# A change to a kernel

A Trainium2 kernel in raw Bass. Each change is traced through the code before it is run; then its result is given, and at the end why.

## The inputs

From the reference program:

~~~python
D_MODEL = 1024
BATCH = 1
SEQ = 256
DEPTH = 2
GRID_W = 64
CTX_LEN = 256
N_MIXERS = 2
EPS = 1e-6
HY_SHORT_K = 3
HY_EMB_BANDS = 16
HY_EMB_DIM = 1 + 2 * HY_EMB_BANDS
HY_FILTER_HIDDEN = 64
HY_INNER_MLPS = 2
HY_DECAY_TARGET = 1e-2
HY_FAST_DECAY_PCT = 0.3
HY_SLOW_DECAY_PCT = 1.5
MLA_HEADS = D_MODEL // 128
MLA_NOPE = 128
MLA_ROPE = 64
MLA_QK = MLA_NOPE + MLA_ROPE
MLA_V = 128
MLA_Q_LORA = 384
MLA_KV_LORA = 256
ROPE_BASE = 10000.0
Q_BLOCK = 128
SOFTMAX_SCALE = MLA_QK ** -0.5
N_EXPERTS = 16
N_GROUPS = 4
EXPERTS_PER_GROUP = N_EXPERTS // N_GROUPS
TOPK_GROUPS = 1
TOP_K = 2
D_EXPERT = 512
D_SHARED = 512
kernel_name = "hybrid_hyena_mla_grouped_moe_dit"
F32 = jnp.float32
~~~

The reference program's inputs, by name, type and shape:

~~~text
x: float32 [1, 256, 1024]
c: float32 [1, 1024]
ctx: float32 [1, 256, 1024]
c_ctx: float32 [1024]
ada_w: float32 [2, 1024, 6144]
ada_b: float32 [2, 6144]
norm_mix_g: float32 [2, 1024]
norm_ffn_g: float32 [2, 1024]
hy_in_w: float32 [1, 1024, 3072]
hy_in_b: float32 [1, 3072]
hy_conv_w: float32 [1, 3, 3072]
hy_conv_b: float32 [1, 3072]
hy_f_w1: float32 [1, 33, 64]
hy_f_b1: float32 [1, 64]
hy_f_w2: float32 [1, 2, 64, 64]
hy_f_b2: float32 [1, 2, 64]
hy_f_w3: float32 [1, 64, 2048]
hy_sin_freq: float32 [1, 64]
hy_f_bias: float32 [1, 1024]
hy_out_w: float32 [1, 1024, 1024]
hy_out_b: float32 [1, 1024]
mla_wq_down: float32 [1, 1024, 384]
mla_q_norm_g: float32 [1, 384]
mla_wq_up: float32 [1, 384, 1536]
mla_wkv_down: float32 [1, 1024, 320]
mla_kv_norm_g: float32 [1, 256]
mla_wkv_up: float32 [1, 256, 2048]
mla_q_head_g: float32 [1, 192]
mla_k_head_g: float32 [1, 192]
mla_wo: float32 [1, 1024, 1024]
router_w: float32 [1024, 16]
router_bias: float32 [16]
exp_w1: float32 [2, 16, 1024, 512]
exp_w3: float32 [2, 16, 1024, 512]
exp_w2: float32 [2, 16, 512, 1024]
sh_w1: float32 [2, 1024, 512]
sh_w3: float32 [2, 1024, 512]
sh_w2: float32 [2, 512, 1024]
~~~

## The kernel

This version passes the check below. Parts that the changes do not touch are left out, as marked.

~~~python
from contextlib import ExitStack
import numpy as np
import concourse.bass as bass
from concourse import mybir
ACT = mybir.ActivationFunctionType
ALU = mybir.AluOpType
AX = mybir.AxisListType
F32 = mybir.dt.float32
I32 = mybir.dt.int32
P = 128
D = 1024
DC = D // P
SEQ = 256
TILES = 2 * SEQ // P
LAT_TILES = SEQ // P
DEPTH = 2
EPS = 1e-6
N_MOD = 6
SHIFT1, SCALE1, GATE1, SHIFT2, SCALE2, GATE2 = range(N_MOD)
HID = 64
# ... lines 21 to 38 left out
SLOTS = 6
# ... lines 40 to 81 left out
class Link:
    def __init__(self, eng, sem):
        self.eng, self.sem, self.n, self.off = eng, sem, 0, 0
    def __call__(self, ins):
        self.n += 1
        ins.then_inc(self.sem, 1)
        self.eng.wait_ge(self.sem, self.off + self.n)
# ... lines 89 to 93 left out
def build(nc, a, out):
    with ExitStack() as ctx:
# ... lines 96 to 101 left out
        mod_d = dram("mod_rows", [DEPTH, 2, N_MOD * D])
# ... lines 103 to 106 left out
        blk = sb("blocks", 5 * 4096)
        dft_t = sb("dft", 2048)
# ... lines 109 to 116 left out
        def B(block, at, words):
            return blk[:, block * 4096 + at:block * 4096 + at + words]
# ... lines 119 to 140 left out
        mod_cols = sm(32).rearrange("p (k s c) -> p k s c", k=2, s=2)
        gain_col = sm(DC)
# ... lines 143 to 157 left out
        w_loaded = [sem(f"w_loaded{s}") for s in range(SLOTS)]
        w_loaded_in = [sem(f"w_loaded_in{u}") for u in range(2)]
        w_used = [sem(f"w_used{s}") for s in range(SLOTS)]
        names = """phase link_dve link_act ld_const ld_cond ld_x ld_hy ld_filt ld_taps ld_dft ld_rows ld_rows2 ld_lat ld_cols
            silu_c hy_turned f_pre f_arg f_sin f_w3 f_h f_k f_kdone
            ad_done ad_ready ad_ld0 ad_ld1 ad_st0 ad_st1
            n_ssq n_var n_std n_h n_T n_hT n_st0 n_st1
            ip_pm ip_z ip_u ip_c ip_vg ip_vt ip_ve
            cv_x cv_y cv_xfree cv_inv cv_yt op_y op_x
            l_down l_ssq l_var l_std l_lat l_T l_TT l_up l_hssq l_hvar l_hstd l_hn l_v l_hr l_HT l_hevac
            a_s a_m a_p a_pn a_pT a_PT a_o a_ot pool_st ordered""".split()
        S = {n: sem(n) for n in names}
        once = {n: sem(n) for n in "logits aff sel pos hot idxp idx eid rw ld ga0 ga1 comb".split()}
        moe_names = "h13 silu hid hT hidT y yev xT xTe xg0 xg1 cur yst".split()
        e_loaded = [[sem(f"expert_loaded{s}_{l}") for s in range(SLOTS)] for l in range(DEPTH)]
        e_used = [[sem(f"expert_used{s}_{l}") for s in range(SLOTS)] for l in range(DEPTH)]
        M = [once | {n: sem(f"{n}_{l}") for n in moe_names} for l in range(DEPTH)]
        loads, landed = [0] * SLOTS, [0] * SLOTS
        W, LANDED = {}, {}
        before_experts = []
        def book(name, s, times=1, own_sem=False):
# ... lines 179 to 195 stand in the diff
            before_experts.append([n + 1 for n in loads])
        book_moe(0)
        for name, s in (("wqd", 3), ("wkvd", 4), ("wkvu", 5), ("wqu0", 0), ("wqu1", 1), ("wo0", 2), ("wo1", 3)):
            book(name, s)
# ... lines 200 to 204 left out
        def freed(ins, name):
            ins.then_inc(w_used[W[name][0]], 1)
        def looped_pairs(eng, l):
            eng.wait_ge(M[l]["eid"], l + 1)
# ... lines 209 to 221 stand in the diff
        f_own = slot(5)
        f_rn, f_bias = f_own[:, 0:D], f_own[:, D:2 * D]
        f_pos, f_arg, f_n = (f_own[:, 2 * D + 256 * k:2 * D + 256 * (k + 1)] for k in range(3))
        f_h = [f_own[:, 2 * D + 256 * (3 + k):2 * D + 256 * (4 + k)] for k in range(3)]
        f_w1, f_par = f_own[:, 3584:3584 + HID], f_own[:, 3584 + 3 * HID:3584 + 3 * HID + 4]
        f_w2 = [f_own[:, 3584 + HID * (1 + k):3584 + HID * (2 + k)] for k in range(2)]
        f_hfb = B(1, 0, 4096).rearrange("p (t n) -> p t n", t=2)
        f_mag = B(2, 0, 4096).rearrange("p (t n) -> p t n", t=2)
# ... lines 230 to 235 left out
        vgtok = B(2, 0, 4096).rearrange("p (t d) -> p t d", d=D)
# ... lines 237 to 270 left out
        mla_g = dft_t[:, 768:768 + 2 * QK]
        mla_pe = [dft_t[:, 1152 + k * ROPE:1152 + (k + 1) * ROPE] for k in range(2)]
        o_gate = dft_t[:, 768:1792]
        hssq, hvar, hstd, hrstd = (dft_t[:, 1792 + 8 * k:1800 + 8 * k] for k in range(4))
        a_nm, a_sum = dft_t[:, 1824:1828], dft_t[:, 1828:1832]
# ... lines 276 to 279 left out
        def mod_row(l, stream, k):
            return mod_d[l, stream:stream + 1, k * D:(k + 1) * D].partition_broadcast(P)
        def row(ap):
            return ap.rearrange("(o n) -> o n", o=1).partition_broadcast(P)
        block = ctx.enter_context(nc.Block())
        ended = {}
# ... lines 286 to 292 stand in the diff
                s, n = W[name]
                sp.wait_ge(w_used[s], n + 1 + i)
                dst = slot(s, dst_words)
                if shape:
                    dst = dst.rearrange(shape[0], **shape[1])
                sp.dma_start(dst, src).then_inc(w_loaded[s], 16)
            def ada(l, q):
                return a["ada_w"][l, :, bass.ds(q * 512, 512)].rearrange("(p c) n -> p c n", c=DC)
            k8 = ("p (c n) -> p c n", {"c": DC})
            sp.dma_start(cst[:, :], a["c_small"]).then_inc(S["ld_const"], 16)
            for s, v in enumerate((a["c"][0], a["c_ctx"])):
                sp.dma_start(cT[:, 8 * s:8 * s + 8], v.rearrange("(p c) -> p c", c=DC)).then_inc(S["ld_cond"], 16)
            dma = sp.dma_start
            dma(f_pos[0:EMB, :], a["c_pos"]).then_inc(S["ld_filt"], 16)
            dma(f_w1[0:EMB, :], a["hy_f_w1"][0]).then_inc(S["ld_filt"], 16)
            dma(f_par[0:HID, 0:1], a["hy_f_b1"][0].rearrange("(n o) -> n o", o=1)).then_inc(S["ld_filt"], 16)
            dma(f_par[0:HID, 3:4], a["hy_sin_freq"][0].rearrange("(n o) -> n o", o=1)).then_inc(S["ld_filt"], 16)
            for k in range(2):
                dma(f_w2[k][0:HID, :], a["hy_f_w2"][0, k]).then_inc(S["ld_filt"], 16)
                dma(f_par[0:HID, 1 + k:2 + k], a["hy_f_b2"][0, k].rearrange("(n o) -> n o", o=1)
                    ).then_inc(S["ld_filt"], 16)
            for q, (w, k) in enumerate((("hy_in_b", 24), ("hy_conv_w", 72), ("hy_conv_b", 24))):
                at = (0, 24, 96)[q]
# ... lines 316 to 335 stand in the diff
                    sp.wait_ge(w_used[s], n + 1 + i)
                    src = a["hy_in_w"][0].rearrange("(p c) (q m n) -> p c q m n", c=DC, q=3, n=P)
                    dst = slot(s, 3072).rearrange("p (q c n) -> p q c n", q=3, c=DC)
# ... lines 339 to 347 stand in the diff
            def experts(l):
                up = "(p c) n -> p c n"
                load(f"sh1_{l}", 4096, a["sh_w1"][l].rearrange(up, c=DC), 0, k8)
                load(f"sh3_{l}", 4096, a["sh_w3"][l].rearrange(up, c=DC), 0, k8)
                load(f"sh2_{l}", 4096, a["sh_w2"][l].rearrange(up, c=FC), 0, ("p (c n) -> p c n", {"c": FC}))
                pairs = looped_pairs(sp, l)
                def tile_weights(j, b, i=None):
                    e = sp.value_load(eid_i[0:1, bass.ds(j, 1)], min_val=0, max_val=E - 1)
                    for k, (w, c) in enumerate(((1, DC), (3, DC), (2, FC))):
                        s = 3 * b + k
                        if i is None:
                            sp.wait_ge(w_used[s], before_experts[l][s])
                        else:
                            sp.wait_ge(e_used[l][s], i + 1)
                        src = a[f"exp_w{w}"][l, bass.ds(e, 1), :, :].rearrange("o (p c) n -> p (o c) n", c=c)
                        sp.dma_start(slot(s).rearrange("p (c n) -> p c n", c=c), src).then_inc(e_loaded[l][s], 16)
# ... lines 364 to 370 left out
            for s in range(SLOTS):
                sp.wait_ge(e_used[0][s], pairs + 1)
            load("wqd", 3072, a["mla_wq_down"][0].rearrange("(p c) n -> p c n", c=DC), 0, k8)
            load("wkvd", 2560, a["mla_wkv_down"][0].rearrange("(p c) n -> p c n", c=DC), 0, k8)
            load("wkvu", 4096, a["mla_wkv_up"][0].rearrange("(c p) n -> p c n", p=P), 0,
                 ("p (c n) -> p c n", {"c": 2}))
            for n in range(2):
                load(f"wqu{n}", 2304, a["mla_wq_up"][0, :, n * 768:(n + 1) * 768].rearrange("(c p) n -> p c n", p=P),
                     0, ("p (c n) -> p c n", {"c": 3}))
            for n in range(2):
                load(f"wo{n}", 4096, a["mla_wo"][0, :, n * 512:(n + 1) * 512].rearrange("(h p) n -> p h n", p=P), 0, k8)
            experts(1)
# ... lines 383 to 389 stand in the diff
            pe.transpose(bank(7, 120), hy_rows[0:120, :], ident[0:120, 0:120]).then_inc(S["hy_turned"], 1)
            def filter_layer(k):
                if k == 0:
                    pe.wait_ge(S["ld_filt"], 16 * N_FILT)
                    mm(bank(0, SEQ, HID), f_w1[0:EMB, :], f_pos[0:EMB, :], start=True, stop=True
                       ).then_inc(S["f_pre"], 1)
                else:
                    pe.wait_ge(S["f_sin"], k)
                    mm(bank(k, SEQ, HID), f_w2[k - 1][0:HID, :], f_h[k - 1][0:HID, :], start=True, stop=True
                       ).then_inc(S["f_pre"], 1)
            def filter_taps():
                pe.wait_ge(S["f_sin"], 3)
                pe.wait_ge(S["ld_taps"], 32)
                for j in range(8):
                    t, n = j % 2, j // 2
                    if j >= 4:
                        pe.wait_ge(S["f_h"], j - 3)
                    mm(bank(j % 4), f_h[2][0:HID, t * P:(t + 1) * P], f_w3[0:HID, n * 512:(n + 1) * 512],
                       start=True, stop=True).then_inc(S["f_w3"], 1)
            def filter_norm():
                pe.wait_ge(S["f_sin"], 4)
                for half in range(2):
                    for k in range(4):
                        t, side = k % 2, k // 2
                        m = mm(bank(4 + half), C(C_ONES, P),
                               f_mag[:, t, side * D + half * 512:side * D + half * 512 + 512],
                               start=(k == 0), stop=(k == 3))
                m.then_inc(S["f_w3"], 1)
            def filter_transform():
                pe.wait_ge(S["f_h"], 9)
                pe.wait_ge(S["ld_dft"], 32)
                for j in range(8):
                    comp, ft, half = j // 4, (j // 2) % 2, j % 2
                    if j >= 4:
                        pe.wait_ge(S["f_kdone"], j - 3)
                    for t in range(2):
                        m = mm(bank(j % 4), dft_fwd[:, t, comp * SEQ + ft * P:comp * SEQ + ft * P + P],
                               f_sd[:, comp, t, half * 512:half * 512 + 512], start=(t == 0), stop=(t == 1))
                    m.then_inc(S["f_k"], 1)
            def ada_piece(name, n, b, i=0):
                if not isinstance(n, int) or n >= 2:
                    pe.wait_ge(S["ad_ready"], n - 1)
                wait_piece(pe, name, i)
                w = piece(name).rearrange("p (c n) -> p c n", c=DC)
                for c in range(DC):
                    m = mm(mod_psum[b], scT[:, c, :], w[:, c, :], start=(c == 0), stop=(c == DC - 1))
                m.then_inc(S["ad_done"], 1)
                pe.drain().then_inc(w_used[W[name][0]], 1)
            def norm_turn(k):
                h = norm_places(k)[3]
                for t in range(NORM_TILES[k]):
                    g = NORM_BASE[k] + t
                    pe.wait_ge(S["n_h"], g + 1)
                    if t >= 2:
                        pe.wait_ge(S["n_hT"], g - 1)
                    for c in range(DC):
# ... lines 446 to 464 stand in the diff
                    name = f"hy_in_{u}"
                    w = piece(name, 3072).rearrange("p (q c n) -> p q c n", q=3, c=DC)
                    pe.wait_ge(w_loaded_in[u], 48 * i + 48)
                    for o, part in enumerate((1, 2, 0)):
                        pe.wait_ge(S["ip_u"], 3 * m_ + o + 1)
                        for c in range(DC):
# ... lines 471 to 482 stand in the diff
                pe.wait_ge(S["cv_y"], k + 1)
                for m4 in range(4):
                    n = 4 * k + m4
# ... lines 486 to 491 left out
            for k in range(4):
                s, half = k % 2, k // 2
                if k >= 1:
                    pe.wait_ge(S["cv_xfree"], k)
                for f in range(4):
                    for t in range(2):
# ... lines 498 to 504 stand in the diff
            end_phase(pe, 4)
            def project(names, lhs, tiles, done, free):
                for n in range(2):
                    for t in range(tiles):
# ... lines 509 to 513 left out
                        w = piece(names[n]).rearrange("p (c n) -> p c n", c=DC)
                        for c in range(DC):
                            m = mm(bank(j % 4), lhs[:, c, t * P:(t + 1) * P], w[:, c, :], start=(c == 0), stop=(c == 7))
                        m.then_inc(done, 1)
                    pe.drain().then_inc(w_used[W[names[n]][0]], 1)
# ... lines 519 to 522 left out
            def moe(l):
# ... lines 524 to 537 left out
                def up(pieces, lhs):
                    for k, (s, loaded, count, used) in enumerate(pieces):
                        pe.wait_ge(loaded, count)
# ... lines 541 to 548 left out
                def down(g, b, piece_, first=False):
                    s, loaded, count, used = piece_
# ... lines 551 to 553 left out
                    pe.wait_ge(loaded, count)
# ... lines 555 to 567 left out
                def turn_tokens(j, b, count):
                    pe.wait_ge(m_[f"xg{b}"], count)
# ... lines 570 to 661 left out
            pe.drain().then_inc(w_used[W["wqd"][0]], 1)
            for name in ("wkvd", "wkvu", "wqu0", "wqu1"):
                pe.sem_inc(w_used[W[name][0]], 1)
# ... lines 665 to 700 left out
            for n in range(2):
                wait_piece(pe, f"wo{n}")
                w = piece(f"wo{n}").rearrange("p (c n) -> p c n", c=DC)
                for t in range(LAT_TILES):
                    for h in range(H):
                        m = mm(bank(2 * n + t), OT[:, h, t * P:(t + 1) * P], w[:, h, :], start=(h == 0), stop=(h == 7))
                    m.then_inc(S["op_y"], 1)
                pe.drain().then_inc(w_used[W[f"wo{n}"][0]], 1)
            end_phase(pe, 11)
            norm_turn(3)
            end_phase(pe, 12)
            moe(1)
        @block.scalar
        def _(act):
            A = nc.scalar.activation
            link = Link(act, S["link_act"])
            dma = act.dma_start
            dma(router_b, row(a["router_bias"])).then_inc(S["ld_lat"], 16)
            for k, (w, c) in enumerate([("mla_q_norm_g", c) for c in range(3)] + [("mla_kv_norm_g", c) for c in range(2)]):
                dma(lat_g[:, k:k + 1], a[w][0, c * P:(c + 1) * P].rearrange("(p o) -> p o", o=1)
# ... lines 721 to 734 stand in the diff
                for s in range(2 if l == 0 else 1):
# ... lines 736 to 749 stand in the diff
                    link(m)
# ... lines 751 to 756 stand in the diff
                        act.wait_ge(S["n_h"], g + 1)
                        dma(h2_d[k // 2][t * P:(t + 1) * P, :], h[:, (t % 2) * D:(t % 2 + 1) * D]
                            ).then_inc(S[f"n_st{t % 2}"], 16)
                    act.wait_ge(S["n_T"], g + 1)
                    A(hT[:, :, t * P:(t + 1) * P], banks(2 * (t % 2), 2).rearrange("p (c n) -> p c n", n=P), ACT.Copy
                      ).then_inc(S["n_hT"], 1)
                if k % 2 == 1:
# ... lines 764 to 773 stand in the diff
                for u in range(2):
                    m_ = 2 * i + u
                    act.wait_ge(S["ip_pm"], m_ + 1)
                    for o, part in enumerate((1, 2, 0)):
                        act.wait_ge(S["ip_z"], 3 * m_ + o + 1)
                        act.wait_ge(S["ip_c"], 3 * m_ + o + 1)
# ... lines 780 to 785 stand in the diff
            end_phase(act, 4)
            load_rows(1)
            end_phase(act, 5)
            norm(1)
            act.wait_ge(S["n_h"], NORM_BASE[1] + 4)
            def moe_loads(l):
                dma(moe_rw, a["router_w"].rearrange("(p c) e -> p c e", c=DC)).then_inc(M[l]["rw"], 16)
                dma(moe_g2[:, 0, :], mod_row(l, 0, GATE2)).then_inc(M[l]["ld"], 16)
                if l == 0:
                    dma(moe_g2[:, 1, :], mod_row(l, 1, GATE2)).then_inc(M[l]["ld"], 16)
            end_phase(act, 6)
            moe_loads(0)
            act.wait_ge(S["pool_st"], 16)
            def moe(l):
                m_, nt, nx = M[l], TOKEN_TILES[l], EXPERT_TILES[l]
                act.wait_ge(m_["logits"], l + 1)
                A(moe_aff[:, 0:nt * E], bank(7)[:, 0:nt * E], ACT.Sigmoid).then_inc(m_["aff"], 1)
                def silu(g, b):
                    act.wait_ge(m_["h13"], g + 1)
                    A(moe_hid[b], bank(0), ACT.Silu).then_inc(m_["silu"], 1)
                def hidden_t(g, b):
                    act.wait_ge(m_["hT"], g + 1)
                    A(moe_hidT[b].rearrange("p c n -> p (c n)"), bank(4), ACT.Copy).then_inc(m_["hidT"], 1)
                def result(g, dst):
                    act.wait_ge(m_["y"], g + 1)
                    A(dst, banks(5, 2), ACT.Copy).then_inc(m_["yev"], 1)
# ... lines 812 to 830 left out
                with act.Fori(0, pairs) as i:
                    for u in range(2):
                        silu(2 * i + nt + 2 + u, u)
                        expert_result(2 * i + 1 + u)
# ... lines 835 to 842 stand in the diff
            dma(mla_g[:, 0:QK], row(a["mla_q_head_g"][0])).then_inc(S["ld_rows2"], 16)
            dma(mla_g[:, QK:2 * QK], row(a["mla_k_head_g"][0])).then_inc(S["ld_rows2"], 16)
            def latent(n):
# ... lines 846 to 848 left out
                m = A(mla_sq[:, 0:width], bank(0, width), ACT.Square, accum_out=ssq[:, k:k + 1])
                if not is_q:
                    link(m)
                    m = A(mla_sq[:, 0:ROPE], psum[:, 0, KV_LORA:KV_LORA + ROPE], ACT.Square,
# ... lines 853 to 856 left out
                A(std[:, 0:1], var[:, 0:1], ACT.Sqrt).then_inc(S["l_std"], 1)
            latent(0)
            for n in range(6):
# ... lines 860 to 868 left out
                A(hstd, hvar, ACT.Sqrt).then_inc(S["l_hstd"], 1)
# ... lines 870 to 872 left out
            dma(o_gate, mod_row(1, 0, GATE1)).then_inc(S["ld_rows2"], 16)
# ... lines 874 to 888 left out
            A(a_PT[:, 1, :, P:2 * P], bank(3).rearrange("p (k n) -> p k n", n=P), ACT.Copy).then_inc(S["a_PT"], 1)
# ... lines 890 to 897 left out
        def _(dve):
# ... lines 899 to 903 left out
            def sine_argument(k):
                if k == 0:
                    dve.wait_ge(S["ld_filt"], 16 * N_FILT)
                dve.wait_ge(S["f_pre"], k + 1)
                if k:
                    dve.wait_ge(S["f_sin"], k)
                link(ts(f_arg[0:HID, :], bank(k, SEQ, HID), f_par[0:HID, k:k + 1], f_par[0:HID, 3:4], ALU.add, ALU.mult))
                link(ts(f_n[0:HID, :], f_arg[0:HID, :], 1.0 / (2.0 * np.pi), ROUND, ALU.mult, ALU.add))
                link(ts(f_n[0:HID, :], f_n[0:HID, :], -ROUND, None, ALU.add))
                link(stt(f_arg[0:HID, :], f_n[0:HID, :], -TWO_PI_HI, f_arg[0:HID, :], ALU.mult, ALU.add))
                link(stt(f_arg[0:HID, :], f_n[0:HID, :], -TWO_PI_LO, f_arg[0:HID, :], ALU.mult, ALU.add))
                ts(f_arg[0:HID, :], f_arg[0:HID, :], 3.1415925, -3.1415925, ALU.min, ALU.max).then_inc(S["f_arg"], 1)
            def taps():
                dve.wait_ge(S["ld_taps"], 32)
                for j in range(8):
                    t, n = j % 2, j // 2
                    dve.wait_ge(S["f_w3"], j + 1)
                    m = tt(f_hfb[:, t, n * 512:(n + 1) * 512], bank(j % 4),
                           f_decay[:, t, (n % 2) * 512:(n % 2) * 512 + 512], ALU.mult)
                    if j < 7:
                        m.then_inc(S["f_h"], 1)
                    else:
                        link(m)
                dve.wait_ge(S["f_h"], 7)
                dve.memset(f_hfb[0:1, 0, D:2 * D], 0.0).then_inc(S["f_h"], 1)
            def even_odd():
                dve.wait_ge(S["f_w3"], 9)
                dve.wait_ge(S["f_h"], 8)
                link(dve.reciprocal(f_rn, banks(4, 2)))
                link(tt(f_sd[:, 0], f_hfb[:, :, 0:D], f_hfb[:, :, D:2 * D], ALU.add))
                tt(f_sd[:, 1], f_hfb[:, :, 0:D], f_hfb[:, :, D:2 * D], ALU.subtract).then_inc(S["f_h"], 1)
            def transform():
                dve.wait_ge(S["ld_dft"], 32)
                for j in range(8):
                    comp, ft, half = j // 4, (j // 2) % 2, j % 2
                    dve.wait_ge(S["f_k"], j + 1)
                    cols = slice(half * 512, half * 512 + 512)
                    tt(f_K[:, 2 * comp + ft, cols], bank(j % 4), f_rn[:, cols], ALU.mult).then_inc(S["f_kdone"], 1)
                    if comp == 0:
                        dve.wait_ge(S["f_kdone"], j + 1)
                        link(tt(f_K[:, ft, cols], f_K[:, ft, cols], f_bias[:, cols], ALU.add))
# ... lines 945 to 955 stand in the diff
                    g = NORM_BASE[k] + t
                    if t >= 2:
# ... lines 958 to 963 stand in the diff
                for s in range(2):
# ... lines 965 to 980 stand in the diff
                rows, gain, junk, h = norm_places(k)
                nt = NORM_TILES[k]
                streams = 2 if k < 3 else 1
                dve.wait_ge(S["n_ssq"], k + 1)
                ts(var[:, 0:nt], ssq[:, 0:nt], 1.0 / D, EPS, ALU.mult, ALU.add).then_inc(S["n_var"], 1)
                rows_seen[0] += 16 * (2 * streams + 1)
                dve.wait_ge(S["ld_rows"], rows_seen[0])
                for s in range(streams):
                    r = rows[:, 2 * s * D:(2 * s + 1) * D]
                    link(stt(r, r, 1.0, gain, ALU.add, ALU.mult))
                dve.wait_ge(S["n_std"], k + 1)
                link(dve.reciprocal(rstd[:, 0:nt], std[:, 0:nt]))
                for t in range(nt):
                    g, s = NORM_BASE[k] + t, t // 2
                    hb = h[:, (t % 2) * D:(t % 2 + 1) * D]
                    if t >= 2:
                        dve.wait_ge(S["n_T"], g - 1)
                        if k % 2 == 1:
                            dve.wait_ge(S[f"n_st{t % 2}"], 16)
                    link(stt(hb, X[:, t, :], rstd[:, t:t + 1], rows[:, 2 * s * D:(2 * s + 1) * D], ALU.mult, ALU.mult))
                    tt(hb, hb, rows[:, (2 * s + 1) * D:(2 * s + 2) * D], ALU.add).then_inc(S["n_h"], 1)
            dve.memset(B(3, 0, 3 * 516), 0.0).then_inc(S["ip_c"], 3)
            dve.sem_inc(S["ip_ve"], 1)
            par = hy_par.rearrange("p (v m) -> p v m", m=8)
            with dve.Fori(0, 4) as i:
                link.enter(i, 2 * 6)
                for u in range(2):
                    m_ = 2 * i + u
                    cp(pm[u], par[:, :, bass.ds(m_, 1)].rearrange("p v o -> p (v o)")).then_inc(S["ip_pm"], 1)
                    dve.wait_ge(S["ip_pm"], m_ + 1)
                    for o, part in enumerate((1, 2, 0)):
# ... lines 1012 to 1016 left out
                        dst = tmp if o < 2 else x0T[:, bass.ds(m_, 1), :].rearrange("p o (s t) -> p (o s) t", s=2)
                        stt(dst, src[:, :, 2:SEQ + 2], k[2], tmp, ALU.mult, ALU.add).then_inc(S["ip_c"], 1)
                        if o == 1:
# ... lines 1020 to 1029 stand in the diff
                s, half = k % 2, k // 2
                for m4 in range(4):
                    dve.wait_ge(S["cv_inv"], 4 * k + m4 + 1)
                    dst = x0T[:, 4 * half + m4, s * SEQ:(s + 1) * SEQ]
                    tt(dst, bank(4 + m4 % 2, SEQ), dst, ALU.mult).then_inc(S["cv_yt"], 1)
            for k in range(4):
# ... lines 1036 to 1043 left out
                for f in range(2):
# ... lines 1045 to 1049 left out
                    if f == 1:
                        dve.sem_inc(S["cv_xfree"], 1)
                    tt(Y[:, f], Y[:, f], t0, ALU.subtract)
                    m = tt(Y[:, 2 + f], Y[:, 2 + f], t1, ALU.add)
# ... lines 1054 to 1060 stand in the diff
            end_phase(dve, 4)
            dve.wait_ge(S["ld_rows2"], 48)
            for n in range(2):
                for t in range(TILES):
                    j = n * TILES + t
                    cols = slice(n * 512, n * 512 + 512)
                    dve.wait_ge(S["op_y"], j + 1)
# ... lines 1068 to 1072 left out
            end_phase(dve, 5)
            norm(1)
# ... lines 1075 to 1296 left out
            for n in range(2):
                for t in range(LAT_TILES):
                    j = 2 * n + t
                    cols = slice(n * 512, n * 512 + 512)
                    dve.wait_ge(S["op_y"], 8 + j + 1)
# ... lines 1302 to 1309 left out
        def _(pool):
            def moe(l):
                m_, nt, nx = M[l], TOKEN_TILES[l], EXPERT_TILES[l]
                pool.wait_ge(m_["idx"], l + 1)
                def gather(j, b):
                    nc.gpsimd.tensor_copy(idx_cur[:, b:b + 1], idx_i[:, bass.ds(j, 1)]).then_inc(m_["cur"], 1)
                    pool.wait_ge(m_["cur"], j + 1)
                    pool.sem_inc(S["ordered"], 1)
                    nc.gpsimd.indirect_dma_start(
                        moe_xg[b], None, h2_d[l][:, :],
                        bass.IndirectOffsetOnAxis(ap=idx_cur[:, b:b + 1], axis=0)).then_inc(m_[f"xg{b}"], 16)
# ... lines 1321 to 1325 left out
                with pool.Fori(0, pairs) as i:
# ... lines 1327 to 1330 left out
                pool.sem_inc(S["ordered"], 1)
                for t in range(nt):
                    if t >= 2:
                        pool.wait_ge(m_["comb"], t - 1)
                    for k in range(2):
                        nc.gpsimd.indirect_dma_start(
# ... lines 1337 to 1377 stand in the diff
            pool.wait_ge(S["pool_st"], 32)
INPUTS = ["x", "c", "ctx", "c_ctx", "ada_w", "ada_b", "norm_mix_g", "norm_ffn_g", "hy_in_w", "hy_in_b", "hy_conv_w",
          "hy_conv_b", "hy_f_w1", "hy_f_b1", "hy_f_w2", "hy_f_b2", "hy_f_w3", "hy_sin_freq", "hy_f_bias", "hy_out_w",
          "hy_out_b", "mla_wq_down", "mla_q_norm_g", "mla_wq_up", "mla_wkv_down", "mla_kv_norm_g", "mla_wkv_up",
          "mla_q_head_g", "mla_k_head_g", "mla_wo", "router_w", "router_bias", "exp_w1", "exp_w3", "exp_w2", "sh_w1",
          "sh_w3", "sh_w2"]
def kernel(**inputs):
# ... lines 1385 to 1390 left out
    out = nc.dram_tensor("out", [1, SEQ, D], F32, kind="ExternalOutput").ap()
    build(nc, aps, out)
    return run(nc, [arrays], core_ids=[0]).results[0]["out"]
~~~

## The check

Each version is built for the chip and then run in the instruction-level simulator with its race detector on. The run must end, and the outputs must be finite and agree with the reference within bounds. A version can fail by a data race, a semaphore race, a deadlock, NaN or inf, wrong values, a read of memory that it has not written, or a refusal by the build. The simulator fills memory that was never written with NaN and refuses most reads of bytes that still belong to an earlier tile. The race detector takes semaphore waits and drains, with what follows from them, as order. Queue order serves between TensorE's matmuls and transposes, except in the row-tile case below; on another engine it does not order a compute instruction's write after an earlier compute instruction's read, whatever the distance. It also counts as data races, when nothing orders them, two engines on one PSUM bank and 32-partition quadrant, reads included; two matmuls from different row tiles of one tiling mode into one bank and quadrant; and two Pool instructions in which different Q7 cores both read or both write the same 16 partitions, the cores being counted from each operand's start partition. A wait on an engine's compute instruction covers its earlier compute instructions. Most reads of SBUF or PSUM bytes last written under another tensor's name are refused, padding included.

## Change 1, to the kernel above

~~~diff
--- before.py
+++ after.py
@@ -179,17 +179,16 @@
             W[name], LANDED[name] = (s, loads[s]), landed[s]
             loads[s] += times
             landed[s] += 0 if own_sem else times
-        for u in range(8):
-            book(f"ada0_{u}", u % 5)
+        for u in range(4):
+            book(f"ada_first{u}", u)
         for u in range(2):
-            book(f"ada0_loop{u}", 3 + u, 2)
-        for u in range(2):
-            book(f"hy_in_{u}", u, 4, True)
+            book(f"hy_in_{u}", 4 + u, 4, True)
+            book(f"ada0_{u}", u, 4)
             book(f"ada1_{u}", 2 + u, 4)
-        for k, s in enumerate((4, 5, 2, 3)):
-            book(f"ada1_tail{k}", s)
-        book("hy_out0", 0)
-        book("hy_out1", 1)
+        for k, s in enumerate((4, 0, 2, 5)):
+            book(f"ada_last{k}", s)
+        book("hy_out0", 1)
+        book("hy_out1", 3)
         def book_moe(l):
             for w, s in ((1, 4), (3, 5), (2, 3)):
                 book(f"sh{w}_{l}", s)
@@ -209,13 +208,14 @@
             return eng.value_load(pairs_i[0:1, 0:1], min_val=1, max_val=(EXPERT_TILES[l] - 2) // 2)
         def norm_places(k):
             if k == 0:
-                return None, None, B(3, 0, 1024), B(3, 1024, 2048)
+                return None, None, B(0, 3072, 1024), B(3, 1024, 2048)
             if k == 1:
                 return B(4, 0, 4096), B(2, 0, 1024), B(2, 1024, 1024), B(2, 2048, 2048)
             return B(1, 0, 4096), B(2, 0, 1024), B(2, 1024, 1024), B(2, 2048, 2048)
         NORM_TILES = [4, 4, 4, 2]
         NORM_BASE = [0, 4, 8, 12]
         hT = B(0, 0, 4096).rearrange("p (c t) -> p c t", c=DC)
+        mod_first = [B(0, 512 * (n // 2), 512)[32 * (n % 2):32 * (n % 2) + 2, :] for n in range(4)]
         mod_piece = [mod_t[32 * b:32 * b + 2, :] for b in range(2)]
         mod_psum = [psum[32 * b:32 * b + 2, 6, :] for b in range(2)]
         hy_rows = hy_rows_t[:, :]
@@ -286,7 +286,16 @@
         def end_phase(eng, name):
             ended.setdefault(name, len(ended) + 1)
             eng.drain().then_inc(S["phase"], 1)
-            eng.wait_ge(S["phase"], 4 * ended[name])
+            eng.wait_ge(S["phase"], 3 * ended[name])
+        def mod_stored(eng, pieces):
+            for b in range(2):
+                eng.wait_ge(S[f"ad_st{b}"], 8 * pieces)
+        def load_cols(eng, l):
+            for s in range(2):
+                for k, which in enumerate((SCALE1, SHIFT1)):
+                    eng.dma_start(mod_cols[:, k, s, :], mod_d[l, s, which * D:(which + 1) * D]
+                                  .rearrange("(p c) -> p c", c=DC)).then_inc(S["ld_cols"], 16)
+            eng.dma_start(gain_col, a["norm_mix_g"][l].rearrange("(p c) -> p c", c=DC)).then_inc(S["ld_cols"], 16)
         @block.sync
         def _(sp):
             def load(name, dst_words, src, i=0, shape=None):
@@ -316,20 +325,18 @@
                 src = a[w][0].rearrange("(r n) -> r n", n=P) if w != "hy_conv_w" else \
                     a[w][0].rearrange("k (r n) -> (k r) n", n=P)
                 dma(hy_rows[at:at + k, :], src).then_inc(S["ld_hy"], 16)
-            for u in range(8):
-                load(f"ada0_{u}", 4096, ada(0, u), 0, k8)
+            for u in range(4):
+                load(f"ada_first{u}", 4096, ada(0, u), 0, k8)
                 if u == 0:
                     dma(f_w3[0:HID, :], a["hy_f_w3"][0]).then_inc(S["ld_taps"], 16)
                     dma(f_decay, a["c_decay"].rearrange("(t p) d -> p t d", p=P)).then_inc(S["ld_taps"], 16)
-                if u == 1:
-                    dma(dft_t[:, :], a["c_dft"]).then_inc(S["ld_dft"], 16)
-                    dma(f_bias, row(a["hy_f_bias"][0])).then_inc(S["ld_dft"], 16)
-                if u == 3:
+                if u == 2:
                     dma(X[:, 0:2, :], a["x"][0].rearrange("(t p) d -> p t d", p=P)).then_inc(S["ld_x"], 16)
                     dma(X[:, 2:4, :], a["ctx"][0].rearrange("(t p) d -> p t d", p=P)).then_inc(S["ld_x"], 16)
-            with sp.Fori(0, 2) as i:
-                for u in range(2):
-                    load(f"ada0_loop{u}", 4096, ada(0, 8 + 2 * i + u), i, k8)
+            dma(dft_t[:, :], a["c_dft"]).then_inc(S["ld_dft"], 16)
+            dma(f_bias, row(a["hy_f_bias"][0])).then_inc(S["ld_dft"], 16)
+            mod_stored(sp, 4)
+            load_cols(sp, 0)
             with sp.Fori(0, 4) as i:
                 for u in range(2):
                     s, n = W[f"hy_in_{u}"]
@@ -339,9 +346,10 @@
                     for q in range(3):
                         sp.dma_start(dst[:, q], src[:, :, q, bass.ds(2 * i + u, 1), :].rearrange("p c o n -> p c (o n)")
                                      ).then_inc(w_loaded_in[u], 16)
-                    load(f"ada1_{u}", 4096, ada(1, 2 * i + u), i, k8)
+                    load(f"ada0_{u}", 4096, ada(0, 4 + 2 * i + u), i, k8)
+                    load(f"ada1_{u}", 4096, ada(1, 1 + 2 * i + u), i, k8)
             for k in range(4):
-                load(f"ada1_tail{k}", 4096, ada(1, 8 + k), 0, k8)
+                load(f"ada_last{k}", 4096, ada(1, (0, 9, 10, 11)[k]), 0, k8)
             for n in range(2):
                 load(f"hy_out{n}", 4096, a["hy_out_w"][0, :, n * 512:(n + 1) * 512]
                      .rearrange("(m p) n -> p m n", p=P), 0, k8)
@@ -383,7 +391,7 @@
         @block.tensor
         def _(pe):
             mm = pe.matmul
-            for s in range(SLOTS):
+            for s in range(SLOTS - 1):
                 pe.sem_inc(w_used[s], 1)
             pe.wait_ge(S["ld_const"], 16)
             pe.wait_ge(S["ld_hy"], 48)
@@ -446,19 +454,20 @@
                         m = pe.transpose(banks(2 * (t % 2), 2)[:, c * P:(c + 1) * P],
                                          h[:, (t % 2) * D + c:(t % 2) * D + D:DC], ident)
                     m.then_inc(S["n_T"], 1)
+            filter_layer(0)
             pe.wait_ge(S["silu_c"], 1)
-            between = {0: lambda: filter_layer(0), 1: lambda: filter_layer(1), 2: lambda: filter_layer(2),
-                       3: filter_taps, 4: filter_norm, 5: filter_transform}
-            for n in range(8):
-                ada_piece(f"ada0_{n}", n, n % 2)
-                if n in between:
-                    between[n]()
-            pe.wait_ge(S["f_kdone"], 8)
+            for n in range(4):
+                ada_piece(f"ada_first{n}", n, n % 2)
+                if n < 2:
+                    filter_layer(n + 1)
+            filter_taps()
+            pe.wait_ge(S["f_h"], 7)
             norm_turn(0)
-            with pe.Fori(0, 2) as i:
-                for u in range(2):
-                    ada_piece(f"ada0_loop{u}", 8 + 2 * i + u, u, i)
+            filter_norm()
+            pe.wait_ge(S["n_hT"], NORM_TILES[0])
+            filter_transform()
             end_phase(pe, "start")
+            pe.sem_inc(w_used[5], 1)
             with pe.Fori(0, 4) as i:
                 for u in range(2):
                     m_ = 2 * i + u
@@ -471,12 +480,13 @@
                             m = mm(bank(3 * u + o), w[:, part, c, :], hT[:, c, :], start=(c == 0), stop=(c == DC - 1))
                         m.then_inc(S["ip_z"], 1)
                     pe.drain().then_inc(w_used[W[name][0]], 1)
-                    ada_piece(f"ada1_{u}", 12 + m_, u, i)
+                    ada_piece(f"ada0_{u}", 4 * i + 2 * u + 4, 0, i)
                     pe.wait_ge(S["ip_vg"], m_ + 1)
                     pe.wait_ge(S["ip_ve"], m_ + 1)
                     for t in range(TILES):
                         m = pe.transpose(bank(7)[:, t * P:(t + 1) * P], ip_vgb[:, t * P:(t + 1) * P], ident)
                     m.then_inc(S["ip_vt"], 1)
+                    ada_piece(f"ada1_{u}", 4 * i + 2 * u + 5, 1, i)
             end_phase(pe, 3)
             def conv_back(k):
                 s, half = k % 2, k // 2
@@ -498,7 +508,7 @@
                         m = mm(bank(f), dft_fwd[:, t, f * P:(f + 1) * P], vgtok[:, 2 * s + t, half * 512:half * 512 + 512],
                                start=(t == 0), stop=(t == 1))
                 m.then_inc(S["cv_x"], 1)
-                ada_piece(f"ada1_tail{k}", 20 + k, k % 2)
+                ada_piece(f"ada_last{k}", 20 + k, k % 2)
                 if k >= 1:
                     conv_back(k - 1)
             conv_back(3)
@@ -721,14 +731,6 @@
                     ).then_inc(S["ld_lat"], 16)
             act.wait_ge(S["ld_cond"], 32)
             A(scT, cT.rearrange("p (s c) -> p c s", s=2), ACT.Silu).then_inc(S["silu_c"], 1)
-            for k in range(3):
-                act.wait_ge(S["f_arg"], k + 1)
-                A(f_h[k][0:HID, :], f_arg[0:HID, :], ACT.Sin).then_inc(S["f_sin"], 1)
-            act.wait_ge(S["f_h"], 8)
-            A(f_mag.rearrange("p t n -> p (t n)"), f_hfb.rearrange("p t n -> p (t n)"), ACT.Abs).then_inc(S["f_sin"], 1)
-            def mod_stored(pieces):
-                for b in range(2):
-                    act.wait_ge(S[f"ad_st{b}"], 8 * pieces)
             def load_rows(k):
                 l = k // 2
                 rows, gain = norm_places(k)[:2]
@@ -736,14 +738,8 @@
                     dma(rows[:, 2 * s * D:(2 * s + 1) * D], mod_row(l, s, SCALE2)).then_inc(S["ld_rows"], 16)
                     dma(rows[:, (2 * s + 1) * D:(2 * s + 2) * D], mod_row(l, s, SHIFT2)).then_inc(S["ld_rows"], 16)
                 dma(gain, row(a["norm_ffn_g"][l])).then_inc(S["ld_rows"], 16)
-            def load_cols(l):
-                for s in range(2):
-                    for k, which in enumerate((SCALE1, SHIFT1)):
-                        dma(mod_cols[:, k, s, :], mod_d[l, s, which * D:(which + 1) * D].rearrange("(p c) -> p c", c=DC)
-                            ).then_inc(S["ld_cols"], 16)
-                dma(gain_col, a["norm_mix_g"][l].rearrange("(p c) -> p c", c=DC)).then_inc(S["ld_cols"], 16)
-            def norm(k):
-                junk, h = norm_places(k)[2:]
+            def norm_root(k):
+                junk = norm_places(k)[2]
                 nt = NORM_TILES[k]
                 for t in range(nt):
                     m = A(junk, X[:, t, :], ACT.Square, accum_out=ssq[:, t:t + 1])
@@ -751,6 +747,8 @@
                 act.drain().then_inc(S["n_ssq"], 1)
                 act.wait_ge(S["n_var"], k + 1)
                 A(std[:, 0:nt], var[:, 0:nt], ACT.Sqrt).then_inc(S["n_std"], 1)
+            def norm_turned(k):
+                h, nt = norm_places(k)[3], NORM_TILES[k]
                 for t in range(nt):
                     g = NORM_BASE[k] + t
                     if k % 2 == 1:
@@ -764,10 +762,17 @@
                     base = 16 * (0 if k == 1 else 2)
                     for b in range(2):
                         act.wait_ge(S[f"n_st{b}"], base + 16 * (nt // 2))
-            mod_stored(4)
-            load_cols(0)
+            def norm(k):
+                norm_root(k)
+                norm_turned(k)
+            for k in range(3):
+                act.wait_ge(S["f_arg"], k + 1)
+                A(f_h[k][0:HID, :], f_arg[0:HID, :], ACT.Sin).then_inc(S["f_sin"], 1)
             act.wait_ge(S["ld_x"], 32)
-            norm(0)
+            norm_root(0)
+            act.wait_ge(S["f_h"], 8)
+            A(f_mag.rearrange("p t n -> p (t n)"), f_hfb.rearrange("p t n -> p (t n)"), ACT.Abs).then_inc(S["f_sin"], 1)
+            norm_turned(0)
             end_phase(act, "start")
             act.sem_inc(S["ip_u"], 6)
             with act.Fori(0, 4) as i:
@@ -780,6 +785,7 @@
                         A(ip_u[:, o, :, 1:SEQ + 1], bank(3 * u + o).rearrange("p (s t) -> p s t", s=2), ACT.Identity,
                           bias=pm[u][:, part:part + 1]).then_inc(S["ip_u"], 1)
             end_phase(act, 3)
+            mod_stored(act, 20)
             dma(op_rows[:, 0, :], row(a["hy_out_b"][0])).then_inc(S["ld_rows2"], 16)
             for s in range(2):
                 dma(op_rows[:, 1 + s, :], mod_row(0, s, GATE1)).then_inc(S["ld_rows2"], 16)
@@ -835,8 +841,8 @@
                         hidden_t(2 * i + nt + 2 + u, u)
                 expert_result(2 * pairs + 1)
             moe(0)
-            mod_stored(24)
-            load_cols(1)
+            mod_stored(act, 24)
+            load_cols(act, 1)
             end_phase(act, 7)
             norm(2)
             end_phase(act, 8)
@@ -945,11 +951,17 @@
             def ada_bias(n, b, count):
                 dve.wait_ge(S[f"ad_ld{b}"], count)
                 dve.wait_ge(S["ad_done"], n + 1)
-                tt(mod_piece[b], mod_psum[b], mod_piece[b], ALU.add).then_inc(S["ad_ready"], 1)
+                dst = mod_first[n] if isinstance(n, int) and n < 4 else mod_piece[b]
+                tt(dst, mod_psum[b], dst, ALU.add).then_inc(S["ad_ready"], 1)
             def norm_cols(k):
-                h = norm_places(k)[3]
+                norm_var(k)
+                norm_scale(k)
+                norm_modulate(k)
+            def norm_var(k):
                 dve.wait_ge(S["n_ssq"], k + 1)
                 ts(var[:, 0:TILES], ssq[:, 0:TILES], 1.0 / D, EPS, ALU.mult, ALU.add).then_inc(S["n_var"], 1)
+            def norm_scale(k):
+                h = norm_places(k)[3]
                 dve.wait_ge(S["n_std"], k + 1)
                 link(dve.reciprocal(rstd[:, 0:TILES], std[:, 0:TILES]))
                 for t in range(TILES):
@@ -958,6 +970,7 @@
                         dve.wait_ge(S["n_T"], g - 1)
                     ts(h[:, (t % 2) * D:(t % 2 + 1) * D], X[:, t, :], rstd[:, t:t + 1], None, ALU.mult
                        ).then_inc(S["n_h"], 1)
+            def norm_modulate(k):
                 dve.wait_ge(S["ld_cols"], 80 * (k // 2 + 1))
                 link(stt(mod_cols[:, 0], mod_cols[:, 0], 1.0, bc(gain_col, 1, 2), ALU.add, ALU.mult))
                 dve.wait_ge(S["n_hT"], NORM_BASE[k] + TILES)
@@ -965,16 +978,17 @@
                     for c in range(DC):
                         part = hT[:, c, s * SEQ:(s + 1) * SEQ]
                         ts(part, part, mod_cols[:, 0, s, c:c + 1], mod_cols[:, 1, s, c:c + 1], ALU.mult, ALU.add)
-            between = {0: lambda: sine_argument(0), 1: lambda: sine_argument(1), 2: lambda: sine_argument(2),
-                       3: taps, 4: even_odd, 5: transform}
-            for n in range(8):
-                ada_bias(n, n % 2, 16 * (n // 2 + 1))
-                if n in between:
-                    between[n]()
-            norm_cols(0)
-            with dve.Fori(0, 2) as i:
-                for u in range(2):
-                    ada_bias(8 + 2 * i + u, u, 16 * i + 80)
+            sine_argument(0)
+            for n in range(4):
+                ada_bias(n, n % 2, 16)
+                if n < 2:
+                    sine_argument(n + 1)
+            norm_var(0)
+            taps()
+            norm_scale(0)
+            even_odd()
+            transform()
+            norm_modulate(0)
             end_phase(dve, "start")
             rows_seen = [0]
             def norm(k):
@@ -1020,10 +1034,11 @@
                             dve.wait_ge(S["ip_c"], 3 + 3 * m_ + 2)
                             tt(ip_vgb.rearrange("p (s t) -> p s t", s=2), ip_t[:, 0], ip_t[:, 1], ALU.mult
                                ).then_inc(S["ip_vg"], 1)
-                    ada_bias(12 + m_, u, 16 * i + 112)
+                    ada_bias(4 * i + 2 * u + 4, 0, 32 * i + 16 * u + 32)
                     dve.wait_ge(S["ip_vt"], m_ + 1)
                     ts(vgtok[:, :, bass.ds(m_ * P, P)], bank(7).rearrange("p (t n) -> p t n", n=P), 1.0, None, ALU.mult
                        ).then_inc(S["ip_ve"], 1)
+                    ada_bias(4 * i + 2 * u + 5, 1, 32 * i + 16 * u + 32)
                 link.leave(4)
             end_phase(dve, 3)
             def back(k):
@@ -1054,7 +1069,7 @@
                     if f == 0:
                         link(m)
                 m.then_inc(S["cv_y"], 1)
-                ada_bias(20 + k, k % 2, 16 * (11 + k // 2))
+                ada_bias(20 + k, k % 2, 16 * (10 + k // 2))
                 if k >= 1:
                     back(k - 1)
             back(3)
@@ -1337,41 +1352,41 @@
                             moe_gat[:, t % 2, k, :], None, y_d[:, :],
                             bass.IndirectOffsetOnAxis(ap=slot_i[:, k * nt + t:k * nt + t + 1], axis=0)
                         ).then_inc(m_[f"ga{t % 2}"], 16)
-            def bias_piece(n, b):
-                flat = a["ada_b"].rearrange("l n -> (l n)")
-                pool.dma_start(mod_piece[b], flat[bass.ds(n * 512, 512)].rearrange("(o n) -> o n", o=1)
+            flat_bias = a["ada_b"].rearrange("l n -> (l n)")
+            def bias_piece(q, b):
+                pool.dma_start(mod_piece[b], flat_bias[bass.ds(q * 512, 512)].rearrange("(o n) -> o n", o=1)
                                .partition_broadcast(2)).then_inc(S[f"ad_ld{b}"], 16)
-            def store_piece(l, n, b, count, more=True):
+            def store_piece(n, l, q, b, count, then=None):
                 pool.wait_ge(S["ad_ready"], n + 1)
                 pool.sem_inc(S["ordered"], 1)
-                pool.dma_start(mod_d[l, :, bass.ds((n - 12 * l) * 512, 512)], mod_piece[b]
-                               ).then_inc(S[f"ad_st{b}"], 16)
-                pool.wait_ge(S[f"ad_st{b}"], count)
-                pool.sem_inc(S["ordered"], 1)
-                if more:
-                    bias_piece(n + 2, b)
-            bias_piece(0, 0)
-            bias_piece(1, 1)
-            for n in range(8):
-                store_piece(0, n, n % 2, 16 * (n // 2 + 1))
-            with pool.Fori(0, 2) as i:
-                for u in range(2):
-                    store_piece(0, 8 + 2 * i + u, u, 16 * i + 80)
-            end_phase(pool, "start")
+                pool.dma_start(mod_d[l, :, bass.ds(q * 512, 512)], mod_piece[b]).then_inc(S[f"ad_st{b}"], 16)
+                if then is not None:
+                    pool.wait_ge(S[f"ad_st{b}"], count)
+                    pool.sem_inc(S["ordered"], 1)
+                    bias_piece(then, b)
+            for b in range(2):
+                pool.dma_start(blk[32 * b:32 * b + 2, 0:D].rearrange("p (k n) -> p k n", k=2),
+                               flat_bias[0:2 * D].rearrange("(k two n) -> two k n", two=2, n=512)[b]
+                               .partition_broadcast(2)).then_inc(S[f"ad_ld{b}"], 16)
+            for n in range(4):
+                pool.wait_ge(S["ad_ready"], n + 1)
+                pool.dma_start(mod_d[0, :, n * 512:(n + 1) * 512], mod_first[n]).then_inc(S[f"ad_st{n % 2}"], 16)
+                if n < 2:
+                    bias_piece((4, 13)[n], n)
             with pool.Fori(0, 4) as i:
                 for u in range(2):
-                    store_piece(1, 12 + 2 * i + u, u, 16 * i + 112)
-            end_phase(pool, 3)
-            for n in range(20, 24):
-                store_piece(1, n, n % 2, 16 * (n // 2 + 1), n < 22)
+                    n, count = 4 * i + 2 * u + 4, 32 * i + 16 * u + 48
+                    store_piece(n, 0, 2 * i + u + 4, 0, count, 2 * i + u + 5)
+                    store_piece(n + 1, 1, 2 * i + u + 1, 1, count, 2 * i + u + 14)
+            store_piece(20, 1, 0, 0, 16 * 11, 22)
+            store_piece(21, 1, 9, 1, 16 * 11, 23)
+            store_piece(22, 1, 10, 0, 16 * 12)
+            store_piece(23, 1, 11, 1, 16 * 12)
+            pool.wait_ge(S["op_y"], 1)
             first_unsure = TOKEN_TILES[0] * TOP_K
             pool.dma_start(y_d[first_unsure * P:, :].rearrange("(t p) d -> p t d", p=P),
                            bc(dft_t[:, 0:D], 1, T_MAX - first_unsure)).then_inc(S["pool_st"], 16)
-            for k in range(4, 7):
-                end_phase(pool, k)
             moe(0)
-            for k in range(7, 13):
-                end_phase(pool, k)
             moe(1)
             pool.wait_ge(M[1]["comb"], TILES + LAT_TILES)
             pool.dma_start(out[0].rearrange("(t p) d -> p t d", p=P), X[:, 0:LAT_TILES, :]).then_inc(S["pool_st"], 16)
~~~

### Trace

1. The hunks, in order.
- Bookings: ada_first0..3 in slots 0..3; hy_in in slots 4, 5; ada0 loop in 0, 1; ada1 loop in 2, 3; ada_last in 4, 0, 2, 5; hy_out in 1, 3.
- `norm_places(0)`: the junk moves from block 3 to `B(0, 3072, 1024)`. New `mod_first` lies in block 0, words 0..1023, partitions 0-1 and 32-33.
- `end_phase` counts 3 engines. `mod_stored` and `load_cols` become shared helpers, called by SP for layer 0.
- SP: load order, `mod_stored(sp, 4)`, the ada0 and ada1 loads inside the hy_in loop, ada_last.
- PE: `w_used[5]` is granted after "start"; new order of filter, ada and norm.
- ACT: `norm` is split into `norm_root` and `norm_turned`; `mod_stored(4)` goes from its head; `mod_stored(act, 20)` is added after phase 3.
- DVE: `norm_cols` is split in three, with new ada counts.
- Pool: first biases into `blk`, new stores, no phases, a wait on `op_y`.

2. Slots. Does hy_in_1 overwrite the filter's `f_own = slot(5)`? SP waits `w_used[5]` >= 1, and `pe.sem_inc(w_used[5], 1)` follows `end_phase(pe, "start")`, which takes in DVE's `transform()`, the last reader of `f_rn` and `f_bias`. Closed. Slot 4: the initial grant gives 1, and hy_in_0 asks n+1+i = 1 at i=0 and 4 at i=3, with PE's drain adding one a trip. Slot 0: ada_first0 asks 1, ada0_0 at i=0 asks 2, and `ada_piece` grants it.

3. Phases. Pool calls no `end_phase` any more; PE, ACT and DVE each call "start", 3, 4, 5. Three increments per phase match `3 * ended[name]`.

4. Does the start deadlock? PE runs filter_layer(0), then the ada_first pieces with two filter layers between. Piece 2 waits `ad_ready` >= 1 and piece 3 waits 2. DVE runs sine_argument(0), ada_bias(0), sine_argument(1), ada_bias(1), sine_argument(2), ada_bias(2) and ada_bias(3). These interleave. ACT does three sines, then `norm_root(0)`, answered by `norm_var(0)`. `taps()` gives 7 increments of `f_h` and the memset makes 8, which frees ACT's `f_mag`. PE's `norm_turn(0)` at t=0 and 1 needs `n_h` 1 and 2 from `norm_scale(0)`; t=2 needs `n_hT` >= 1, given by `norm_turned(0)` after `f_mag`. `filter_norm` needs `f_sin` 4. SP meanwhile waits only for stores. `norm_modulate` waits `ld_cols` 80, five DMAs of 16. No cycle.

5. PSUM. Can `norm_turn(0)` overwrite bank 3 while tap 7 is read? PE's wait `f_h` >= 7 does not cover tap 7, whose increment goes to the link. But `norm_turn` also waits `n_h` >= 1, from `norm_scale`, and DVE issues that after tap 7's `link(m)`. The link's wait orders it. `filter_transform` into banks 0..3 follows `n_hT` >= 4, so ACT's reads are over. `filter_norm` uses banks 4 and 5. Clean.

6. Block 0 at the start, since it has new tenants. Words 0..1023, partitions 0-1 and 32-33: Pool's bias DMAs write, DVE's `tt(dst, mod_psum[b], dst, ALU.add)` writes `mod_first[n]`, and then Pool reads with `pool.dma_start(mod_d[0, :, n * 512:(n + 1) * 512], mod_first[n]).then_inc(S[f"ad_st{n % 2}"], 16)`. The first half is ordered: `ad_ld` 16 precedes DVE and `ad_ready` n+1 precedes the store.

7. Who writes those bytes next? `hT = B(0, 0, 4096)` with c=8, t=512. ACT's tile t=0 evacuation, `A(hT[:, :, t * P:(t + 1) * P], ...)`, writes words 512c..512c+127 on all 128 partitions: words 0..127 and 512..639 among them. `mod_first[0]` is words 0..511 on partitions 0-1, `mod_first[1]` the same on 32-33, and `mod_first[2]` and `[3]` words 512..1023. All four tiles together cover every byte of all four pieces.

8. Is the evacuation ordered after the stores' reads? Only `ad_st0` and `ad_st1` announce these stores. Waits on them at the start: `mod_stored(sp, 4)` on SP, value 32 each. ACT's former `mod_stored(4)`, which stood before `norm(0)`, is removed. ACT's waits up to the evacuation are `ld_cond`, `f_arg` 1..3, `ld_x` 32, `n_var`, `f_h` 8 and `n_T`.

9. Does one of these lead to `ad_st` through another engine? `n_T` comes from PE, whose prior waits are `ld_filt`, `silu_c`, `ad_ready`, the w_loaded of ada_first, `f_sin` 3, `ld_taps`, `f_h` and `n_h`. `n_h` comes from DVE, after `ad_ld`, `ad_done`, `f_pre`, `f_sin`, `n_ssq`, `f_w3`, `n_std`. SP issues all of the loads concerned before `mod_stored(sp, 4)`. What SP issues after it, `load_cols` and hy_in, is first awaited in `norm_modulate` and in the hy_in loop, both after the evacuation. `ad_ready` shows only that DVE's sum is ready, not that the DMA read it. Pool's later bias_piece DMAs are not awaited before either. So nothing orders the four reads before ACT's writes of `hT`.

10. Could issue order serve? The store is a Pool DMA and the writer is ACT. The Trainium skill's DMA page says that the ordering an author has is the completion semaphore, and that a DMA's data movement is spread over independent engines. There is no such wait here, so this is a write after a read with no order, on every schedule as far as semaphores go, even if the store usually finishes first.

11. The new junk at words 3072..4095 of block 0 does not touch `mod_first`; ACT's drain in `norm_root` separates junk from `hT`. That one is safe.

12. Loop counts. `ad_ld0`: initial 16, bias_piece(4) makes 32; DVE asks 32 at i=0,u=0, 48 at u=1, and 144 at i=3,u=1. `ad_st0`: 32 after the first stores, 48 after piece 4, and Pool asks 32i+16u+48. At i=3,u=1 `then` is 12 and 21, the flat pieces (1,0) and (1,9), matching store_piece(20) and (21). `mod_stored(act, 20)` asks 160 per semaphore, that is 10 stores each: 2 + 8. Piece 4's PSUM write waits `ad_ready` >= 3, which frees half 0 of bank 6. These agree.

13. The SP wait of 32 on `ad_st0` cannot be met by piece 4's store, since that needs phase "start", which needs `ld_cols`, which SP issues after the wait. Pool's read of `dft_t` waits `op_y` 1 and is covered for ACT by `pool_st`. The exact places of `f_sd`, `f_K` and `f_decay` are in left-out lines and carry no weight here.

14. Weighing: no deadlock, count error or space problem shows in the printed lines. The forecast is a data race, met early: ACT's first `hT` evacuation against Pool's DMA reads of `mod_first` in block 0.

Verdict before the run: it fails with a data race (chance of passing: 6 in 100).

### Result

The version failed with a data race.

~~~text
RaceCondition: Single-core race (core 0)
WRITE(blocks) without proper synchronization with prior op READ(blocks) that updates ad_st0 to 16, but this WRITE only waited on ad_st0 >= 0. The prior op is SDMA packets on SWDGE queue 0 (qPoolDynamic) engines 0,1 (#2 on engine 0).
Prior Instruction I-4422 :  PL DMACopy wait:S[ad_ready]>=1 out=[dt.float32@mod_rows_set:[[6144, 2], [1, 512]]] in=[dt.float32@blocks_set:[[20480, 2], [1, 512]]] queue=qPoolDynamic mode=Copy oob_is_err=True cce_op=AluOpType.bypass single_packet=False ant_dge_precooked=False  update:S[ad_st0]+=16
Current Instruction I-2381 : ACT Activation wait:S[n_T]>=1 out=[dt.float32@blocks_set:[[20480, 128], [512, 8], [1, 128]]] in=[dt.float32@psum_set:[[4096, 128], [1, 1024]], 0, 1, 0] func=ActivationFunctionType.Copy  update:S[n_hT]++1
~~~

## Trying a fix

Steps 7 to 9 found it: I-4422 is the `ad_st0` store reading `mod_first[0]`, I-2381 the `hT` evacuation waiting only on `n_T`. A repair can give ACT both `ad_st0` and `ad_st1` at 32 before `norm_turned(0)`, covering all four stores.

~~~diff
--- before.py
+++ after.py
@@ -773,4 +773,5 @@
             act.wait_ge(S["f_h"], 8)
             A(f_mag.rearrange("p t n -> p (t n)"), f_hfb.rearrange("p t n -> p (t n)"), ACT.Abs).then_inc(S["f_sin"], 1)
+            mod_stored(act, 4)
             norm_turned(0)
             end_phase(act, "start")
~~~

Each semaphore gets two stores of 16, so 32 means that all four reads of `mod_first` are over. Those stores need only `ad_ready` 1 to 4, which DVE gives before `norm_var(0)`, so no cycle arises. Pieces 4 and 5 are stored after "start", hence after this wait, so no semaphore race follows. The left-out places of `f_sd`, `f_K` and `f_decay` could still hide a second overlap. Chance of passing: 83 in 100.

The patched version passed the check.

The pass confirms that 32 on `ad_st0` and `ad_st1` before `norm_turned(0)` orders the four reads, within the simulator, as the patched version was not run on a chip. The cure adds no excess: tile 0 touches all four pieces. It gives up overlap between the stores and ACT's evacuations; `norm_root(0)` and `f_mag` stay ahead of the wait. The waits need not stand on ACT, as the try has it: on PE, before it first raises `n_T`, they would order ACT's writes too.

## Why change 1 failed

Before an engine overwrites a DMA's source, something has to show that the read is over; a wait on the DMA's completion semaphore, its own or one that reaches it through other waits, does. The check takes waits and drains as order, and the Trainium skill's DMA page names that semaphore. Before the change the pieces lay in `mod_t`, and ACT ran `mod_stored(4)` before `norm(0)`.

The printed code has no other guard: on a chip, a late read would store activations as modulation rows. How often is not known.

The trace in hindsight. Steps 7 to 9 decided it: the overlap, and the missing path to ACT. Recounts hold: 8 × 4 = 32, 160 = 10 stores of 16 on each semaphore, 144 for the last loop bias. The wait lists in steps 8 and 9 are not complete: they leave out ACT's own link in `norm_root`, PE's `ld_const` and `ld_hy`, and DVE's `hy_turned`, `ld_filt`, `ld_taps`, `f_h` and link, none of which leads to `ad_st0` or `ad_st1`. Step 3 rests on a left-out line for PE's phase 5. Step 4 says that SP waits only for stores; its first loads also wait on `w_used`, which PE's first increments meet. The patched version keeps the phase count, slot bookings, block 0 places and loop counts, so its pass supports the closures in steps 2 to 5 and 11 to 13 within the simulator.

To carry over. When a DMA's source buffer is moved into shared space, or a wait on that DMA's completion is removed, find the next writer of those bytes. Unless that writer is a later packet in the same ring, check that a wait on the DMA's own semaphore, or other order that shows the read is over, reaches it; a semaphore for the data being ready does not show it was read.
